# A change to a kernel

A Trainium2 kernel in raw Bass. Each change is traced through the code before it is run; then its result is given, and at the end why.

## The inputs

From the reference program:

~~~python
D_MODEL = 1024
BATCH = 1
SEQ = 256
DEPTH = 1
CHUNK = 64
Q_BLOCK = 128
EPS = 1e-6
MLA_HEADS = 8
MLA_NOPE = 64
MLA_ROPE = 32
MLA_QK = MLA_NOPE + MLA_ROPE
MLA_V = 64
MLA_Q_LORA = 384
MLA_KV_LORA = 256
ROPE_THETA = 10000.0
DIFF_HEADS = 4
DIFF_HEAD_DIM = 64
DIFF_V = 2 * DIFF_HEAD_DIM
REL_BUCKETS = 32
REL_MAX_DIST = 128
MIX_WIDTH = MLA_HEADS * MLA_V + DIFF_HEADS * DIFF_V
IN_WIDTHS = (MLA_Q_LORA, MLA_KV_LORA, MLA_ROPE,
             DIFF_HEADS * 2 * DIFF_HEAD_DIM, DIFF_HEADS * 2 * DIFF_HEAD_DIM, DIFF_HEADS * DIFF_V)
IN_WIDTH = sum(IN_WIDTHS)
IN_SPLITS = np.cumsum(IN_WIDTHS)[:-1].tolist()
N_GROUPS = 4
EXPERTS_PER_GROUP = 4
N_EXPERTS = N_GROUPS * EXPERTS_PER_GROUP
TOP_K = 2
D_EXPERT = 512
DEPTH_2 = 2
N_META = 16
CHUNK_2 = 128
PAD = CHUNK_2 - N_META
CONV_A_WIDTH = D_MODEL
CONV_A_K = 3
SSD_HEAD_DIM = 64
SSD_HEADS = D_MODEL // SSD_HEAD_DIM
SSD_INNER = SSD_HEADS * SSD_HEAD_DIM
SSD_GROUPS = 4
SSD_STATE = 128
SSD_CONV_K = 4
RET_HEADS = 4
def setup_inputs(seed=0):
    out = dict(first_inputs(seed))
    for name, value in second_inputs(seed + 1).items():
        if name != "x":
            out[name + "_2"] = value
    return out
def setup_inputs(seed=0):
    import zlib
    import numpy as np
    out = dict(_drawn_inputs(seed))
    spreads = {}
    factors = {'mla_cq_g': 8.0,
     'mla_ckv_g': 3.457,
     'mla_q_g': 7.144,
     'mla_k_g': 6.988,
     'diff_q_g': 4.896,
     'diff_k_g': 6.652,
     'b_rg': 22.204,
     'b_re': 45.457,
     'ssd_conv_b_2': 2.92,
     'ssd_norm_2': 31.898,
     'norm_ffn_post_2': 3.184,
     'diff_subln_g': 3.257,
     'norm_mix_post_2': 2.767}
    for name, (base, spread) in spreads.items():
        noise = np.random.default_rng([zlib.crc32(name.encode()), seed]).standard_normal(out[name].shape)
        drawn = base * np.exp(spread * noise) if base else spread * noise
        out[name] = __import__('jax').numpy.asarray(drawn.astype(out[name].dtype))
    for name, factor in factors.items():
        out[name] = (out[name] * factor).astype(out[name].dtype)
    return out
~~~

## The kernel

This version passes the check below. Parts that the changes do not touch are left out, as marked.

~~~python
import math
from contextlib import ExitStack
import numpy as np
import concourse.bass as bass
from concourse import mybir
F32 = mybir.dt.float32
F32R = mybir.dt.float32r
I32 = mybir.dt.int32
ACT = mybir.ActivationFunctionType
ALU = mybir.AluOpType
AX_X = mybir.AxisListType.X
D = 1024
SEQ = 256
EPS = 1e-6
KT = D // 128
LAYERS = 2
# ... lines 17 to 23 left out
D_FF = 2816
# ... lines 25 to 27 left out
STRIP = {0: (0, T), 2: (T, 128), 1: (T + 128, 256)}
# ... lines 29 to 31 left out
UNIT = KT * UNIT_COLS
SLOTS = 6
LAYER_SLOTS = 5
GEMM_BANKS = 3
class Signal:
    def __init__(self, sem, per=0, base=0):
        self.sem, self.per, self.base, self.n = sem, per, base, 0
    def at(self, rnd, n):
        return rnd * self.per + (self.base + n) if self.per else self.base + n
# ... lines 41 to 43 left out
    def tick(self, ins, signal):
        ins.then_inc(signal.sem, 1)
        signal.n += 1
        self.last = (signal, signal.n)
        return ins
# ... lines 49 to 52 left out
    def __init__(self, plan, unit, sub, count, bank, start, stop, freer, tokens=None, k0=0):
        self.index, self.unit, self.sub, self.count = len(plan.groups), unit, sub, count
        self.bank, self.start, self.stop, self.freer, self.tokens, self.k0 = bank, start, stop, freer, tokens, k0
        self.freed = 0
        self.before = None
# ... lines 58 to 60 left out
        self.groups, self.units, self.banks = [], [], 0
# ... lines 62 to 64 left out
        self.xbc = hop(2 * SSD_GROUPS + KT, "act")
        self.z = hop(KT, "dve")
        self.conv = hop(3 * KT, "acd")
        self.gate, self.up = [], []
        self.gate.append(hop(KT, "act"))
        self.up.append(hop(KT, "dve"))
        self.ret_q = hop(KT, "dve")
        self.ret_k = hop(KT, "dve")
        self.ret_v = self.rows(4)
# ... lines 74 to 76 left out
        self.sb_q = hop(KT, "act")
        self.sb_k = hop(KT, "act")
        self.sb_v = self.rows(4)
        for _ in range(2):
# ... lines 81 to 85 left out
        for _ in range(KT // 2):
# ... lines 87 to 97 left out
        self.mixer_split = sorted({g.unit for part in (self.xbc, self.z, self.conv, self.ret_q, self.ret_k, self.ret_v, self.ret_g,
                                                       self.sb_q, self.sb_k, self.sb_v, *self.gate,
                                                       self.up[2], self.up[3], self.out) for g in part})
        self.split_from = self.ff[0][0].unit
        self.split_units = len(self.units) - self.split_from
        self.first_use, self.last_use = {}, {}
# ... lines 104 to 106 left out
        self.slot = {u: (u % LAYER_SLOTS, u // LAYER_SLOTS + 1) for u in range(len(self.units))}
# ... lines 108 to 132 left out
        for _ in range(units):
# ... lines 134 to 160 left out
def second_signals(s, signal, plan):
# ... lines 162 to 172 left out
    s.mix_high = signal("mix_high", len(plan.mixer_split))
    s.mix_low = signal("mix_low", len(plan.mixer_split))
# ... lines 175 to 188 left out
    s.xbc = signal("xbc", 16)
# ... lines 190 to 200 left out
    s.y_ready = signal("y_ready", 3)
    s.merged = signal("merged", N_BRANCH * KT)
    s.y_high = signal("y_high", 2)
    s.y_low = signal("y_low", 2)
# ... lines 205 to 232 left out
def second_tensor(pe, nc, m, s, plan, L):
    def group(g, x, arriving=None):
        split, high, low = g.unit - plan.split_from, m.high[(g.unit - plan.split_from) % 3], s.weight_low
        if g.unit in plan.mixer_split:
            split = plan.mixer_split.index(g.unit)
            high, low = m.mixer_high[split], s.mix_low
        slot, n = plan.slot[g.unit]
        if g.index == plan.first_use[g.unit]:
            if split >= 0:
                pe.wait_ge(low.sem, low.at(L, split + 1))
            else:
                pe.wait_ge(m.landed[slot].sem, m.landed[slot].at(L, 16 * n))
# ... lines 245 to 247 left out
        w = m.slots[slot]
        for k in range(g.count):
# ... lines 250 to 252 left out
            if split >= 0 and g.tokens is not None:
                t0, n = g.tokens
                at = k * UNIT_COLS
                ins = split_product(nc, m.gemm[g.bank][:, 0:UNIT_COLS], (x[0][:, k, t0:t0 + 128], x[1][:, k, t0:t0 + 128]),
                                    (high[:, at:at + UNIT_COLS], m.slots_low[slot][:, at:at + UNIT_COLS]), first, last)
            elif split >= 0:
                at = k * UNIT_COLS + g.sub
                ins = split_product(nc, m.gemm[g.bank][:, 0:T], (high[:, at:at + 128], m.slots_low[slot][:, at:at + 128]),
# ... lines 261 to 266 left out
    def tick(ins, signal):
        ins.then_inc(signal.sem, 1)
        signal.n += 1
# ... lines 270 to 288 left out
    for g in plan.xbc:
        group(g, hn, s.input_low if g is plan.xbc[0] else None)
# ... lines 291 to 307 left out
    pe.wait_ge(s.xbc.sem, s.xbc.at(L, 16))
# ... lines 309 to 334 left out
    side = list(plan.gate[0]) + list(plan.up[0])
    spread(0)
    for h in range(SSD_HEADS):
# ... lines 338 to 340 left out
        if h == KT:
            pe.wait_ge(s.y_ready.sem, s.y_ready.at(L, 1))
        group(g, hn if h < KT else m.ya)
# ... lines 344 to 346 left out
        elif h % 2 == 0:
            pe.wait_ge(s.pair_done.sem, s.pair_done.at(L, h // 2 - 1))
        keyed = strips(m.work[:, 8 + h % 2, :], 0)
        at, r = 1024 + 512 * (h // 2 % 2), 64 * (h % 2)
# ... lines 351 to 355 left out
    for g in plan.ret_q:
# ... lines 357 to 361 left out
    for g in plan.ret_k + plan.ret_v + plan.ret_g:
        group(g, hn)
    side = list(plan.gate[1]) + list(plan.up[1])
    for h in range(RET_HEADS):
# ... lines 366 to 376 left out
        for g in side[4 * h:4 * h + 4]:
            if g is plan.up[1][0]:
                pe.wait_ge(s.y_ready.sem, s.y_ready.at(L, 2))
            group(g, hn if g in plan.gate[1] else m.yb)
# ... lines 381 to 383 left out
        else:
            pe.wait_ge(s.act_free.sem, s.act_free.at(L, plan.ret_v[-1].freed))
# ... lines 386 to 393 left out
    for g in plan.sb_q:
        group(g, hn)
    pe.wait_ge(s.ret_out.sem, s.ret_out.at(L, RET_HEADS))
    for h in range(RET_HEADS):
        ins = total([m.ya[:, 2 * h + i, :] for i in range(2)], m.quad[:, 512 * h:512 * h + T])
    tick(ins, s.stat)
    for g in plan.sb_k:
# ... lines 401 to 405 left out
    for g in plan.sb_v:
        group(g, hn)
    def sb_scores(h):
        if h:
            pe.wait_ge(s.sb_read.sem, s.sb_read.at(L, h))
        else:
            pe.wait_ge(s.act_free.sem, s.act_free.at(L, plan.sb_v[-1].freed))
# ... lines 413 to 439 left out
    side = list(plan.gate[2]) + list(plan.up[2])
    sb_scores(0)
    for h in range(SB_HEADS + 2):
        if h < SB_HEADS:
            for g in side[2 * h:2 * h + 2]:
                if g is plan.up[2][0]:
                    pe.wait_ge(s.y_low.sem, s.y_low.at(L, 1))
                group(g, hn if g in plan.gate[2] else (m.yc_high, m.ya_low))
# ... lines 448 to 452 left out
    for g in plan.gate[3]:
        group(g, hn)
    pe.wait_ge(s.y_low.sem, s.y_low.at(L, 2))
    for g in plan.up[3]:
# ... lines 457 to 477 left out
def second_scalar(act, nc, m, s, plan, L):
    own = Own(act)
    tick, settle = own.tick, lambda: own.settle(L)
    f = nc.scalar.activation
    def done(g):
        act.wait_ge(s.gemm.sem, s.gemm.at(L, g.index + 1))
    def root(n_stat, source, out, scale):
        act.wait_ge(s.stat.sem, s.stat.at(L, n_stat))
        tick(f(out, source, ACT.Sqrt, bias=m.eps[:, 0:1], scale=scale), s.std)
# ... lines 487 to 494 left out
    def mixer_high():
        n = len(mixer_highs)
        unit = plan.mixer_split[n]
        mixer_highs.append(unit)
        slot, nth = plan.slot[unit]
        act.wait_ge(m.landed[slot].sem, m.landed[slot].at(L, 16 * nth))
        if unit >= 3:
            act.wait_ge(s.gemm.sem, s.gemm.at(L, plan.last_use[unit - 3] + 1))
        tick(f(m.mixer_high[n], m.slots[slot][:, :], ACT.Copy), s.mix_high)
    def seen(g):
        whole = g.unit if plan.last_use[g.unit] <= g.index else g.unit - 1
        while len(mixer_highs) < len(plan.mixer_split) and plan.mixer_split[len(mixer_highs)] <= whole + 3:
            mixer_high()
    mixer_high()
    root(1, m.single[:, 0:T], m.root[:, :], 1.0 / D)
    mixer_high()
    mixer_high()
    for pair in range(KT // 2):
        act.wait_ge(s.input_whole.sem, s.input_whole.at(L, pair + 1))
        tick(f(m.hn_high[:, 2 * pair:2 * pair + 2, :], m.hn[:, 2 * pair:2 * pair + 2, :], ACT.Copy), s.input_high)
    def conv_tanh(j):
        act.wait_ge(s.conv_done.sem, s.conv_done.at(L, j + 1))
        if j >= 2:
            act.wait_ge(s.xbc.sem, s.xbc.at(L, j - 1))
        tick(f(m.ctanh[:, j % 2, :], m.conv[:, j % 3, :], ACT.Tanh), s.conv_tanh)
    for j, g in enumerate(plan.xbc):
# ... lines 521 to 523 left out
        tick(f(m.cpad[:, j % 4, SSD_K - 1:SSD_K - 1 + T], bank(g), ACT.Copy), s.act_free)
        if j:
            conv_tanh(j - 1)
        seen(g)
# ... lines 528 to 538 left out
        tick(f(out, bank(g), ACT.Tanh, scale=0.5), s.act_step if g.freer == "dve" else s.act_free)
    for j, g in enumerate(plan.z):
# ... lines 541 to 544 left out
        seen(g)
    for t in range(KT):
# ... lines 547 to 550 left out
        tick(f(m.cc[:, t % 2, :], bank(g), ACT.Copy), s.act_free)
        seen(g)
    seen(plan.conv[-1])
    def gate(n, t):
        if n:
            act.wait_ge(s.merged.sem, s.merged.at(L, KT * (n - 1) + t + 1))
        gate_tanh(plan.gate[n][t], m.th[:, t, :])
        seen(plan.gate[n][t])
    for h in range(SSD_HEADS):
# ... lines 560 to 565 left out
        if h < KT:
            gate(0, h)
        else:
            seen(plan.up[0][h - KT])
    act.wait_ge(s.y_raw.sem, s.y_raw.at(L, 1))
    tick(f(m.th[:, :, :], m.yb[:, :, :], ACT.Square), s.squared)
    for g in plan.ret_q:
        seen(g)
    root(2, m.quad[:, :].rearrange("p (g t) -> p g t", g=4)[:, :, 0:T], m.ssd_root[:, :, :], 1.0 / (D // SSD_GROUPS))
    def copy_rows(g, out, u):
        done(g)
        b = KEYS.index(g.tokens)
        tick(f(out[0:g.tokens[1], b, UNIT_COLS * u:UNIT_COLS * (u + 1)], m.gemm[g.bank][0:g.tokens[1], 0:UNIT_COLS], ACT.Copy), s.act_free)
    for g in plan.ret_k:
        seen(g)
    for i, g in enumerate(plan.ret_v):
        copy_rows(g, m.rv, i // 3)
        seen(g)
    for t, g in enumerate(plan.ret_g):
# ... lines 585 to 588 left out
        seen(g)
    side = list(plan.gate[1]) + list(plan.up[1])
# ... lines 591 to 600 left out
    for h in range(RET_HEADS):
        if h + 1 < RET_HEADS:
            ret_decay(h + 1)
        for g in side[4 * h:4 * h + 4]:
            if g in plan.gate[1]:
                gate(1, plan.gate[1].index(g))
            else:
                seen(g)
        act.wait_ge(s.ret_mixed.sem, s.ret_mixed.at(L, h + 1))
        if h == 0:
            act.wait_ge(s.gemm.sem, s.gemm.at(L, plan.up[0][-1].index + 1))
        tick(f(m.ya[:, 2 * h:2 * h + 2, :], m.quad[:, 1024:2048].rearrange("p (e t) -> p e t", e=2)[:, :, 0:T], ACT.Copy), s.ret_out)
    for t, g in enumerate(plan.sb_q):
        done(g)
        if t == 0:
            act.wait_ge(s.y_ready.sem, s.y_ready.at(L, 2))
        tick(f(m.sq[:, t, :], bank(g), ACT.Copy), s.act_free)
        seen(g)
    act.wait_ge(s.centred.sem, s.centred.at(L, 1))
    tick(f(m.th[:, :, :], m.ya[:, :, :], ACT.Square), s.squared)
    for t, g in enumerate(plan.sb_k):
        done(g)
        tick(f(m.sk[:, t, :], bank(g), ACT.Copy), s.act_free)
        seen(g)
    root(4, m.quad[:, :].rearrange("p (g t) -> p g t", g=4)[:, :, 0:T], m.ret_root[:, :, :], 1.0 / RET_D)
    for i, g in enumerate(plan.sb_v):
        copy_rows(g, m.sv, i // 3)
        seen(g)
    act.wait_ge(s.y_ready.sem, s.y_ready.at(L, 3))
    tick(f(m.yc_high[:, :, :], m.ya[:, :, :], ACT.Copy), s.y_high)
    scale = SB_D ** -0.5
    side = list(plan.gate[2]) + list(plan.up[2])
    for h in range(SB_HEADS + 2):
        if h < SB_HEADS:
            act.wait_ge(s.sb_scored.sem, s.sb_scored.at(L, h + 1))
            if h >= 2:
# ... lines 637 to 648 left out
            tick(ins, s.sb_log)
            for g in side[2 * h:2 * h + 2]:
                if g in plan.gate[2]:
                    gate(2, plan.gate[2].index(g))
                else:
                    seen(g)
        if 1 <= h <= SB_HEADS:
            act.wait_ge(s.sb_logw.sem, s.sb_logw.at(L, h))
            for a, b in zip(halves(m.work[:, (h - 1) % 2, :], 0), halves(m.work[:, 6 + (h - 1) % 2, :], 0)):
                ins = f(a, b, ACT.Exp)
            tick(ins, s.sb_exped)
        if h >= 2:
            act.wait_ge(s.sb_mixed.sem, s.sb_mixed.at(L, h - 1))
            if h == 2:
                act.wait_ge(s.gemm.sem, s.gemm.at(L, plan.up[1][-1].index + 1))
            tick(f(m.yb[:, h - 2, :], m.single[:, 0:T], ACT.Copy), s.sb_out)
    settle()
    tick(f(m.yd_high[:, :, :], m.yb[:, :, :], ACT.Copy), s.y_high)
    for t in range(KT):
        gate(3, t)
    for t in range(KT):
        seen(plan.up[3][t])
        if t % 2:
            act.wait_ge(s.merged.sem, s.merged.at(L, (N_BRANCH - 1) * KT + t + 1))
            tick(f(m.merged_high[:, t - 1:t + 1, :], m.merged[:, t - 1:t + 1, :], ACT.Copy), s.merged_high)
    def widths(groups, first=0):
        for t, g in enumerate(groups, first):
            done(g)
            tick(f(m.th[:, t, :], bank(g), ACT.Square), s.width_squared)
            tick(f(m.mix[:, t, :], bank(g), ACT.Copy), s.act_free)
            seen(g)
    widths(plan.out)
    def high(n):
        if n >= plan.split_units:
            return
        unit = plan.split_from + n
        slot, nth = plan.slot[unit]
        act.wait_ge(m.landed[slot].sem, m.landed[slot].at(L, 16 * nth))
        if n >= 3:
            act.wait_ge(s.gemm.sem, s.gemm.at(L, plan.last_use[unit - 3] + 1))
        size = plan.units[unit]
        tick(f(m.high[n % 3][:, 0:size], m.slots[slot][:, 0:size], ACT.Copy), s.weight_high)
# ... lines 691 to 696 left out
    for pair in range(KT // 2):
        act.wait_ge(s.ffn_whole.sem, s.ffn_whole.at(L, pair + 1))
        tick(f(m.ffn_high[:, 2 * pair:2 * pair + 2, :], m.hn[:, 2 * pair:2 * pair + 2, :], ACT.Copy), s.ffn_high)
    for j, four in enumerate(plan.ff):
# ... lines 701 to 709 left out
        at = 2 * j % 4
        tick(f(m.ff_high[:, 2 * j:2 * j + 2, :], m.ff_products[:, at:at + 2, :], ACT.Copy), s.ff_high)
# ... lines 712 to 717 left out
def second_vector(v, nc, m, s, plan, L):
    own = Own(v)
    tick, settle = own.tick, lambda: own.settle(L)
    ts, stt, tt = nc.vector.tensor_scalar, nc.vector.scalar_tensor_tensor, nc.vector.tensor_tensor
    def par(name, i=0, rows=128):
        at = PAR_AT[name][0] + i
        return m.par[0:rows, at:at + 1]
    def done(g):
        v.wait_ge(s.gemm.sem, s.gemm.at(L, g.index + 1))
# ... lines 727 to 732 left out
    def rms_norm(n_std, gain, whole, has_high, high, has_low, low):
# ... lines 734 to 736 left out
        for pair in range(KT // 2 + 1):
            if pair < KT // 2:
                for k in (2 * pair, 2 * pair + 1):
                    tick(stt(m.hn[:, k, :], m.h[:, k, :], par(gain, k), m.root[:, :], ALU.mult, ALU.mult), whole if k % 2 else s.dve_step)
            if pair:
# ... lines 742 to 748 stand in the diff
            v.wait_ge(s.conv_tanh.sem, s.conv_tanh.at(L, j - 2))
        out, x = m.conv[:, j % 3, :], m.cpad[:, j % 4, :]
        tick(ts(out, x[:, 0:T], m.half[:, j * SSD_K:j * SSD_K + 1], m.half[:, 16 * SSD_K + j:16 * SSD_K + j + 1], ALU.mult, ALU.add), s.dve_step)
# ... lines 752 to 755 left out
    def silu(j):
        v.wait_ge(s.conv_tanh.sem, s.conv_tanh.at(L, j + 1))
        tick(stt(m.xc[:, j, :], m.ctanh[:, j % 2, :], 1.0, m.conv[:, j % 3, :], ALU.add, ALU.mult), s.xbc)
    settle()
    for j in range(16):
# ... lines 761 to 766 stand in the diff
    tick(ts(m.dt_arg[:, :], m.single[0:16, 0:T], par("ssd_dt_bias", 0, 16), None, ALU.add), s.dt_range)
    v.wait_ge(s.dt_log.sem, s.dt_log.at(L, 1))
    tick(stt(m.dt[:, :], m.dt_arg[:, :], 0.0, m.dt_log[:, :], ALU.max, ALU.add), s.dve_step)
    settle()
    tick(ts(m.dt_arg[:, :], m.dt[:, :], m.ea[:, 0:1], -1.0, ALU.mult, ALU.mult), s.dve_step)
    settle()
    tick(nc.vector.tensor_tensor_scan(m.acs[:, :], m.ones_row[:, 0:T], m.dt_arg[:, :], 0.0, ALU.mult, ALU.add), s.decay_sum)
# ... lines 774 to 779 stand in the diff
        done(gx)
        u, y = m.upad[:, t % 2, :], m.conv[:, t % 2, :]
        tick(tt(u[:, CONV_K - 1:CONV_K - 1 + T], m.cc[:, t % 2, :], bank(gx), ALU.mult), s.dve_free)
        settle()
        tick(ts(y, u[:, 0:T], par("conv_a", t * CONV_K), None, ALU.mult), s.dve_step)
        for i in range(1, CONV_K):
            settle()
            tick(stt(y, u[:, i:i + T], par("conv_a", t * CONV_K + i), y, ALU.mult, ALU.add), s.dve_step)
# ... lines 788 to 793 stand in the diff
                tick(ts(m.neg_acs[0:n, b, :], m.single[0:n, 32 * b:32 * b + 16], -1.0, None, ALU.mult), s.dve_step)
                ins = nc.vector.tensor_copy(m.dt_col[0:n, b, :], m.single[0:n, 32 * b + 16:32 * b + 32])
                tick(ins, s.columns if b == 2 else s.dve_step)
    settle()
    tick(nc.vector.tensor_copy(m.flag[:, 0:1], m.ones[:, 0:1]), s.y_ready)
# ... lines 799 to 813 left out
        out, at = strips(m.work[:, 4 + h % 2, :], 0), 512 * (h % 2)
# ... lines 815 to 817 left out
    def merge(n, t):
        g = plan.up[n][t]
        done(g)
        v.wait_ge(s.act_free.sem, s.act_free.at(L, plan.gate[n][t].freed))
# ... lines 822 to 830 left out
        at = 1024 + 512 * (j % 2)
# ... lines 832 to 836 left out
    for h in range(SSD_HEADS):
# ... lines 838 to 842 left out
        for i, (a, b, c) in enumerate(zip(halves(m.work[:, 8 + h % 2, :], 0), halves(m.work[:, 6 + h % 2, :], 0), halves(m.work[:, h // 4, :], 0))):
            tick(tt(a, b, c, ALU.mult), s.weighted if i else s.dve_step)
        if h % 2 == 0 and h:
# ... lines 846 to 851 stand in the diff
        done(first)
        tick(tt(out[:, t, :], bank(first), m.cos, ALU.mult), s.dve_step)
        tick(tt(a, bank(first), m.sin, ALU.mult), s.dve_free)
# ... lines 855 to 857 left out
        settle()
        tick(tt(out[:, t, :], out[:, t, :], b, ALU.subtract), s.dve_step)
        tick(tt(out[:, t + 1, :], out[:, t + 1, :], a, ALU.add), s.ret_rotated)
# ... lines 861 to 866 stand in the diff
    for t in range(KT):
# ... lines 868 to 876 stand in the diff
        v.wait_ge(s.ret_decay.sem, s.ret_decay.at(L, h + 1))
        if h >= 2:
# ... lines 879 to 891 stand in the diff
        tick(stt(m.ya[:, t, :], m.ya[:, t, :], 0.5, m.rg[:, t, :], ALU.mult, ALU.mult), s.dve_step)
    settle()
    for t in range(KT):
# ... lines 895 to 900 stand in the diff
        n, gap, q = (halves(m.work[:, i + h % 2, :], 0) for i in (2, 4, 6))
        v.wait_ge(s.sb_abs.sem, s.sb_abs.at(L, h + 1))
        for a, b in zip(n, z):
# ... lines 904 to 915 left out
        for i, (a, b, c) in enumerate(zip(q, z, n)):
            tick(stt(a, b, scale, c, ALU.mult, ALU.subtract), s.sb_read if i else s.dve_step)
    def sb_subtract(h):
        v.wait_ge(s.sb_summed.sem, s.sb_summed.at(L, h + 1))
        for i, (a, b) in enumerate(zip(halves(m.work[:, 6 + h % 2, :], 0), halves(m.quad, 1024 + PSUM_AT))):
            tick(tt(a, a, b, ALU.subtract), s.sb_logw if i else s.dve_step)
# ... lines 922 to 927 left out
    for h in range(SB_HEADS + 2):
# ... lines 929 to 932 left out
        if 1 <= h <= SB_HEADS:
            settle()
            sb_subtract(h - 1)
# ... lines 936 to 952 stand in the diff
        settle()
        v.wait_ge(s.act_free.sem, s.act_free.at(L, (plan.out[-1] if n_std == 4 else plan.down[-1][2][1]).freed))
        for pair in range(KT // 2 + 1):
# ... lines 956 to 964 left out
    def low(n):
        if n >= plan.split_units:
            return
        unit = plan.split_from + n
        slot, size = plan.slot[unit][0], plan.units[unit]
        v.wait_ge(s.weight_high.sem, s.weight_high.at(L, n + 1))
        tick(tt(m.slots_low[slot][:, 0:size], m.slots[slot][:, 0:size], m.high[n % 3][:, 0:size].bitcast(F32), ALU.subtract), s.weight_low)
# ... lines 972 to 976 left out
    for j, four in enumerate(plan.ff):
        at = 2 * j % 4
# ... lines 979 to 989 left out
        v.wait_ge(s.ff_high.sem, s.ff_high.at(L, j + 1))
        both = slice(2 * j, 2 * j + 2)
        tick(tt(m.ff_low[:, both, :], m.ff_products[:, at:at + 2, :], m.ff_high[:, both, :].bitcast(F32), ALU.subtract), s.ff_low)
# ... lines 993 to 1004 stand in the diff
        slot = u % LAYER_SLOTS
        if u >= LAYER_SLOTS:
            sp.wait_ge(s.gemm.sem, s.gemm.at(L, plan.last_use[u - LAYER_SLOTS] + 1))
        else:
            sp.wait_ge(s.gemm.sem, s.gemm.at(L, m.before[slot]))
        src = weights[bass.ds(L * len(plan.units) + u, 1), :, 0:size].rearrange("u p n -> p (u n)")
        sp.dma_start(m.slots[slot][:, 0:size], src).then_inc(m.landed[slot].sem, 16)
# ... lines 1012 to 1016 left out
N_GROUPS, PER_GROUP = 4, 4
EXPERTS = N_GROUPS * PER_GROUP
D_EXPERT = 512
# ... lines 1020 to 1042 left out
class MoePlan:
    def __init__(self):
        self.units, self.first_of = [], []
        for p in range(PAIRS):
            self.first_of.append(len(self.units))
            self.units += [(p, kind, half) for kind in ("gate", "up") for half in range(2)]
# ... lines 1049 to 1051 left out
        self.at = {u: n for n, u in enumerate(self.units)}
    def highs_beside(self, p):
        after = self.first_of[p + 1] + MOE_HIGHS if p + 1 < PAIRS else len(self.units)
# ... lines 1055 to 1058 left out
class FirstPlan:
    def __init__(self):
# ... lines 1061 to 1063 left out
        for i in range(9):
            self.w_in.append(self.add(UNIT))
        self.w_uq = [self.add(3 * 384) for _ in range(2)]
# ... lines 1067 to 1069 left out
        self.w_o = [self.add(UNIT) for _ in range(4)]
        self.last_use = {}
    def add(self, size):
        self.units.append(size)
# ... lines 1074 to 1076 left out
    def signals(self):
        order = []
        for u in range(8):
            order.append(("ada", u, self.ada[u]))
        for i in range(9):
            for t in range(2):
                order.append(("w_in", 2 * i + t, self.w_in[i]))
# ... lines 1084 to 1089 left out
def first_sync(sp, nc, m, s, first, units):
    at = 0
    for u, size in enumerate(first.units):
        if u >= SLOTS:
            sp.wait_ge(s.gemm_first.sem, first.last_use[u - SLOTS] + 1)
        sp.dma_start(m.slots[u % SLOTS][:, 0:size], units[u, :, 0:size]).then_inc(m.landed_first[u % SLOTS].sem, 16)
def expert_sync(sp, nc, m, s, first, moe, units, slot_index):
# ... lines 1097 to 1099 left out
    for n, (p, kind, half) in enumerate(moe.units):
        slot = n % SLOTS
        if n < SLOTS:
            behind = max(u for u in range(len(first.units)) if u % SLOTS == slot)
            sp.wait_ge(s.gemm_first.sem, first.last_use[behind] + 1)
        else:
            sp.wait_ge(s.gemm_moe.sem, s.gemm_moe.at(0, n - SLOTS + 1))
        block, e = p // PER_GROUP, p % PER_GROUP
        row = {"gate": 0, "up": 2, "down": 4}[kind] + half
        if block < N_GROUPS:
# ... lines 1110 to 1115 left out
        sp.dma_start(m.slots[slot][:, :], src).then_inc(m.landed_moe[slot].sem, 16)
ADA_BESIDE = ((4, 2), (2, 2))
def first_tensor(pe, nc, m, s, first):
    index = {(kind, i): n for n, (kind, i, _) in enumerate(first.order)}
    seen = set()
    def weights(unit):
        if unit not in seen:
            seen.add(unit)
            pe.wait_ge(m.landed_first[unit % SLOTS].sem, 16 * (unit // SLOTS + 1))
        return m.slots[unit % SLOTS]
    def tick(ins, signal):
        ins.then_inc(signal.sem, 1)
        signal.n += 1
# ... lines 1129 to 1201 left out
    def more_ada(n):
        for _ in range(min(n, len(rest))):
# ... lines 1204 to 1235 left out
        at = 512 * (i % 2)
# ... lines 1237 to 1301 left out
    before, whole, hot = m.strict[:, STRIP[1][0]:STRIP[1][0] + 128], m.ones[:, :], m.hot_group
    nc.tensor.matmul(m.single[:, 64:68], before, hot[:, 0, :], start=True, stop=True)
    nc.tensor.matmul(m.single[:, 68:72], whole, hot[:, 0, :], start=True, stop=False)
    nc.tensor.matmul(m.single[:, 68:72], before, hot[:, 1, :], start=False, stop=True)
    nc.tensor.matmul(m.single[:, 72:76], whole, hot[:, 0, :], start=True, stop=False)
    tick(nc.tensor.matmul(m.single[:, 72:76], whole, hot[:, 1, :], start=False, stop=True), s.ranked)
# ... lines 1308 to 1310 left out
    for n in range(GATHERS):
# ... lines 1312 to 1317 left out
        elif n >= GEMM_BANKS:
            pe.wait_ge(s.h2_low.sem, 1 if n < GEMM_BANKS + 2 else 2)
        tiles = [(n // KT, n % KT, 0, slice(0, 512))] if n < 16 else [((n - 16) // 2, 4 * (n % 2) + i, 128 * i, slice(512, ROOM)) for i in range(4)]
        for part, k, at, places in tiles:
# ... lines 1322 to 1333 left out
def expert_tensor(pe, nc, m, s, moe):
# ... lines 1335 to 1340 left out
    def weights(n):
        return m.moe_high[n % MOE_HIGHS], m.slots_low[n % SLOTS]
    def wide(p, kind, out):
        block = p // PER_GROUP
        for half in range(2):
# ... lines 1346 to 1348 left out
            for k in range(4):
                at = 512 * k
                ins = product(out, [m.slotted(block, part)[:, 4 * half + k, :] for part in range(2)],
# ... lines 1352 to 1360 left out
    def down(p):
        block, e = p // PER_GROUP, p % PER_GROUP
        if e == 0 and block >= 2:
            pe.wait_ge(s.y_slots_low.sem, block - 1)
        pe.wait_ge(s.turned_low.sem, p + 1)
        for half in range(2):
# ... lines 1367 to 1369 left out
            for k in range(2):
                for cols in range(2):
                    at = 1024 * k + 512 * cols
                    ins = product(m.y_slots(block)[:, 512 * cols:512 * cols + 512], [part[:, 2 * half + k, :] for part in (m.hid_high, m.hid_low)],
                                  (high[:, at:at + 512], low[:, at:at + 512]), e + half + k == 0, e == 3 and half * k == 1)
            ins.then_inc(s.gemm_moe.sem, 1)
    def scatter(t, blocks):
        out = m.scatter_bank(t // 2)[:, 256 * (t % 2):256 * (t % 2) + 256]
        for block in blocks:
            for part in range(2):
                ins = nc.tensor.matmul(out, m.slotted_rows(block, part)[:, 128 * t:128 * t + 128], m.place_t[:, block, :],
                                       start=(block + part + t % 2 == 0), stop=(block == BLOCKS - 1 and part == 1), skip_group_check=True)
        return ins
    gathered_wait(pe, s)
    for p in range(PAIRS):
        if p:
            pe.wait_ge(s.moe_product.sem, p)
        wide(p, "gate", m.gemm[0])
        if p:
            turn(p - 1)
        else:
            pe.wait_ge(s.gates_ready.sem, 1)
            for block in range(BLOCKS):
                for b in range(2):
                    nc.tensor.matmul(m.single[:, 80 + 4 * block:84 + 4 * block], m.place[:, b, 128 * block:128 * block + 128].bitcast(F32), m.hot1[:, b, :],
# ... lines 1395 to 1398 left out
        wide(p, "up", m.gemm[1])
# ... lines 1400 to 1412 left out
def moe_high(act, nc, m, s, moe, n):
# ... lines 1414 to 1416 left out
    nc.scalar.activation(m.moe_high[n % MOE_HIGHS], m.slots[n % SLOTS][:, :], ACT.Copy).then_inc(s.moe_high.sem, 1)
def expert_scalar(act, nc, m, s, moe):
    f = nc.scalar.activation
    def turned_high(p):
        act.wait_ge(s.moe_turned.sem, p + 1)
        f(m.hid_high.rearrange("p a b -> p (a b)"), m.gemm[2], ACT.Copy).then_inc(s.turned_high.sem, 1)
    def y_high(block):
        act.wait_ge(s.gemm_moe.sem, s.gemm_moe.at(0, moe.at[PER_GROUP * block + 3, "down", 1] + 1))
        f(m.slotted_rows(block, 0), m.y_slots(block), ACT.Copy).then_inc(s.y_slots_high.sem, 1)
    for p in range(PAIRS):
        highs = moe.highs_beside(p)
        moe_high(act, nc, m, s, moe, highs[0])
        act.wait_ge(s.gemm_moe.sem, s.gemm_moe.at(0, moe.at[p, "gate", 1] + 1))
# ... lines 1430 to 1440 left out
def moe_low(v, nc, m, s, n):
    v.wait_ge(s.moe_high.sem, n + 1)
    nc.vector.tensor_tensor(m.slots_low[n % SLOTS][:, :], m.slots[n % SLOTS][:, :], m.moe_high[n % MOE_HIGHS].bitcast(F32), ALU.subtract).then_inc(s.moe_low.sem, 1)
def expert_vector(v, nc, m, s, moe):
    low = lambda n: moe_low(v, nc, m, s, n)
    ts, stt, tt = nc.vector.tensor_scalar, nc.vector.scalar_tensor_tensor, nc.vector.tensor_tensor
    def turned_low(p):
        v.wait_ge(s.turned_high.sem, p + 1)
        tt(m.hid_low.rearrange("p a b -> p (a b)"), m.gemm[2], m.hid_high.rearrange("p a b -> p (a b)").bitcast(F32), ALU.subtract).then_inc(s.turned_low.sem, 1)
    def y_low(block):
        v.wait_ge(s.y_slots_high.sem, block + 1)
        tt(m.slotted_rows(block, 1), m.y_slots(block), m.slotted_rows(block, 0).bitcast(F32), ALU.subtract).then_inc(s.y_slots_low.sem, 1)
    for p in range(PAIRS):
        block, e = p // PER_GROUP, p % PER_GROUP
# ... lines 1455 to 1470 left out
        v.wait_ge(s.gemm_moe.sem, s.gemm_moe.at(0, moe.at[p, "up", 1] + 1))
        v.wait_ge(s.moe_product.sem, p + 1)
        stt(hid, hid, m.slot_gates[:, 4 * block + e:4 * block + e + 1], m.gemm[1], ALU.mult, ALU.mult).then_inc(s.moe_hidden.sem, 1)
# ... lines 1474 to 1479 left out
def first_scalar(act, nc, m, s, first, moe):
    index = {(kind, i): n for n, (kind, i, _) in enumerate(first.order)}
    own = Own(act)
    tick, settle = own.tick, lambda: own.settle(0)
    f = nc.scalar.activation
    def done(kind, i):
        act.wait_ge(s.gemm_first.sem, index[kind, i] + 1)
# ... lines 1487 to 1600 left out
def first_vector(v, nc, m, s, first):
    index = {(kind, i): n for n, (kind, i, _) in enumerate(first.order)}
    own = Own(v)
    tick, settle = own.tick, lambda: own.settle(0)
    ts, stt, tt, copy = nc.vector.tensor_scalar, nc.vector.scalar_tensor_tensor, nc.vector.tensor_tensor, nc.vector.tensor_copy
# ... lines 1606 to 1610 left out
        at = PAR1_AT[name][0] + i
# ... lines 1612 to 1638 left out
    before = 15
    for i, (_, bucket) in enumerate(BUCKET_STARTS):
        tick(tt(m.steps[:, 4 * i:4 * i + 4], p1("rel_bias", 4 * bucket, 4), p1("rel_bias", 4 * before, 4), ALU.subtract), s.dve1_step)
        before = bucket
# ... lines 1643 to 1661 left out
    for half in range(2):
        v.wait_ge(s.gemm_first.sem, index["ada", 4 * half + 3] + 1)
# ... lines 1664 to 1686 left out
    def read_ada(pair):
        u = 8 + 2 * pair
        v.wait_ge(s.gemm_first.sem, index["ada", u + 1] + 1)
# ... lines 1690 to 1711 left out
    def shift_scores(i):
# ... lines 1713 to 1717 left out
        tick(stt(m.ss[:, i % 2, :], m.quad[:, 512 * (i % 2):512 * (i % 2) + SCORES], -scale, add, ALU.mult, ALU.subtract), s.scores_read)
# ... lines 1719 to 1758 left out
    for t in range(KT):
        v.wait_ge(s.gemm_first.sem, index["o", t] + 1)
# ... lines 1761 to 1780 left out
    groups = m.logits[:, :, 0:N_GROUPS]
    best(groups, m.top_group, m.hot_group)
    tick(tt(m.group_gap, groups, wide4(m.top_group), ALU.subtract), s.group_gaps)
# ... lines 1784 to 1802 left out
    for b in range(2):
        v.wait_ge(s.h2_high.sem, b + 1)
        tick(tt(m.h2t_low[:, b, :], m.quad[:, 1024 * b:1024 * b + 1024], m.h2t_high[:, b, :].bitcast(F32), ALU.subtract), s.h2_low)
# ... lines 1806 to 1816 left out
    tick(tt(m.top_gap, m.top2, m.top1, ALU.subtract), s.top_gap)
# ... lines 1818 to 1904 left out
def program(nc, units_first, units_moe, units_second, par_first, par_second, const, slot_index, positions, x, meta, out):
    plan, first, moe = LayerPlan(), FirstPlan(), MoePlan()
    first.order = first.signals()
    for n, (_, _, unit) in enumerate(first.order):
        first.last_use[unit] = n
    ctx = ExitStack()
    with ctx:
        offsets = {}
        def sb(name, shape, dt=F32):
            offsets[name] = (nc.sbuf_base + 31) // 32 * 32
            return ctx.enter_context(nc.sbuf_tensor(name, shape, dt))
# ... lines 1916 to 1927 left out
        (m.ident, m.later, m.causal, m.strict, m.lag, m.cos, m.sin, m.halves, m.rotate, m.inv_freq, m.chunks, m.first_of) = (
            const_sb[:, CONST_AT[name][0]:CONST_AT[name][1]] for name, _ in CONST_FIELDS)
        m.ones, m.eps, m.flag = sb("ones", [128, 128]), sb("eps", [128, 1]), sb("flag", [128, 32])
        m.ones_row = sb("ones_row", [16, T])
        m.slots = [sb(f"slot{i}", [128, UNIT]) for i in range(LAYER_SLOTS)]
        spare = sb("spare", [128, KT * T])
        m.slots.append(spare[:, 0:UNIT])
        m.h, m.hn = sb("h", [128, KT, T]), sb("hn", [128, KT, T])
        m.x, m.h1 = m.h[:, :, META:T], m.hn[:, :, 0:SEQ]
        m.par, m.par_all = sb("par", [128, PAR]), sb("par_all", [128, LAYERS, PAR])
        area_x, area_y, work = sb("area_x", [128, 9600]), sb("area_y", [128, 7424]), sb("work", [128, 10 * PACKED])
        ya, yb, th, merged = (sb(name, [128, KT * T]) for name in ("ya", "yb", "th", "merged"))
        m.ya, m.yb, m.th, m.merged = (Area(t).cut(KT, T) for t in (ya, yb, th, merged))
# ... lines 1941 to 1961 left out
        m.slots_low = [rounded(f"slot{i}", UNIT) for i in range(LAYER_SLOTS)] + [spare_rounded[:, 0:UNIT]]
        area_x_rounded, area_y_rounded, work_rounded, ya_rounded, yb_rounded, th_rounded, merged_rounded, hn_rounded = (
            rounded(name, cols) for name, cols in (("area_x", 9600), ("area_y", 7424), ("work", 10 * PACKED), ("ya", KT * T), ("yb", KT * T),
# ... lines 1965 to 1970 left out
        in_x, in_y = [a.cut(UNIT) for _ in range(3)], [b.cut(UNIT) for _ in range(3)]
# ... lines 1972 to 1977 left out
        a.at = v_at + 3 * 1024
        m.yc_high = a.cut(KT, T)
        m.ya_low, m.yb_low, m.merged_low = (Area(t).cut(KT, T) for t in (ya_rounded, yb_rounded, merged_rounded))
        m.mixer_high = []
        for places, first_unit, end in ((in_y, 0, plan.ret_q[0].unit), (beside_q["ret"], plan.ret_q[0].unit, plan.ret_k[0].unit),
                                        (in_x, plan.ret_k[0].unit, plan.sb_q[0].unit), (beside_q["sb"], plan.sb_q[0].unit, plan.sb_k[0].unit),
                                        (in_y, plan.sb_k[0].unit, plan.out[0].unit),
                                        (beside_out, plan.out[0].unit, len(plan.units))):
            here = [unit for unit in plan.mixer_split if first_unit <= unit < end]
            m.mixer_high += [places[n % 3] for n in range(len(here))]
# ... lines 1988 to 2004 left out
        a.at = b.at = 2048
        m.hid_high, m.hid_low = a.cut(4, 128), a.cut(4, 128)
        b.at = a.at
        m.moe_tanh, m.moe_hid = b.cut(512), b.cut(2, 512)
        whole_block = lambda block: area_x_rounded[:, 2048 * block:2048 * block + 2048] if block < N_GROUPS else in_overflow
        m.slotted_rows = lambda block, part: whole_block(block)[:, 1024 * part:1024 * part + 1024]
        m.slotted = lambda block, part: m.slotted_rows(block, part).rearrange("p (k n) -> p k n", k=KT)
# ... lines 2012 to 2018 left out
        m.sq1 = Area(ya).cut(KT, SEQ)
# ... lines 2020 to 2027 left out
        m.sin1, m.cos1, m.angle, m.angle2, m.turns = (a.cut(SEQ, rows=MLA_QK) for _ in range(5))
# ... lines 2029 to 2031 left out
        m.group_gap, m.group_exp, m.hot_group, m.in_group, m.hot1, m.hot2 = (a.cut(2, 4) for _ in range(6))
        m.top_group, m.top1, m.top2, m.top_gap, m.top_exp, m.tmp2, m.w_top1, m.w_top2 = (a.cut(2) for _ in range(8))
        m.chosen, m.tmp8, m.slot_gates, m.crowded = a.cut(4, 4), a.cut(2, 4), a.cut(4 * BLOCKS), a.cut(4)
        m.rank, m.main_start, m.to_overflow, m.over, m.dest = (a.cut(2) for _ in range(5))
# ... lines 2036 to 2039 left out
        a.at = 2 * ROOM
        m.dest_diagonal = a.cut(2, 128)
        a.at = 2 * 1024 + 2 * SEQ
# ... lines 2043 to 2049 left out
        m.y_slots = lambda block: m.quad[:, 1024 * (block % 2):1024 * (block % 2) + 1024]
        m.scatter_bank = lambda i: (m.quad[:, 1024:1536], m.quad[:, 1536:2048], m.gemm[0], m.gemm[1])[i]
        def sem(name):
            return ctx.enter_context(nc.semaphore(name))
# ... lines 2054 to 2056 left out
        def signal(name, per):
            counted.append((name, Signal(sem(name), per, base.get(name, 0))))
# ... lines 2059 to 2071 left out
        m.before = [max(i + 1 - SLOTS,
                        max(plan.last_use[u] for u in range(len(plan.units)) if u % LAYER_SLOTS == i) + 1 - len(plan.groups))
# ... lines 2074 to 2094 left out
        block = ctx.enter_context(nc.Block())
        @block.sync
        def _(sp):
            for to, of in ((m.par1, par_first), (m.x, x), (m.pos_int, positions), (const_sb[:, :], const),
                           (m.par_all[:, :, :], par_second), (m.h[:, :, 0:META], meta)):
                sp.dma_start(to, of).then_inc(m.loaded.sem, 16)
            first_sync(sp, nc, m, s, first, units_first)
            expert_sync(sp, nc, m, s, first, moe, units_moe, slot_index)
            with sp.Fori(0, LAYERS) as layer:
                second_sync(sp, nc, m, s, plan, layer, units_second)
            sp.wait_ge(s.residual.sem, s.residual.at(LAYERS, 0))
            sp.dma_start(out, m.h[:, :, META:T]).then_inc(stored, 16)
            sp.wait_ge(stored, 16)
        @block.tensor
        def _(pe):
            pe.wait_ge(m.loaded.sem, 16 * 6)
            pe.wait_ge(s.constants_set.sem, 1)
            first_tensor(pe, nc, m, s, first)
            expert_tensor(pe, nc, m, s, moe)
            with pe.Fori(0, LAYERS) as layer:
                second_tensor(pe, nc, m, s, plan, layer)
        @block.scalar
        def _(act):
            first_scalar(act, nc, m, s, first, moe)
            expert_scalar(act, nc, m, s, moe)
            with act.Fori(0, LAYERS) as layer:
                second_scalar(act, nc, m, s, plan, layer)
        @block.vector
        def _(v):
            first_vector(v, nc, m, s, first)
            expert_vector(v, nc, m, s, moe)
# ... lines 2126 to 2135 stand in the diff
    k, n = w.shape
    return w.reshape(k // 128, 128, n // cols, cols).transpose(2, 1, 0, 3).reshape(n // cols, 128, k // 128 * cols)
def columns_of(v):
    return v.reshape(-1, 128).T
def packed(fields, at, size, values):
    out = np.zeros((128, size), np.float32)
    for name, _ in fields:
# ... lines 2143 to 2171 left out
def first_units(i):
# ... lines 2173 to 2179 left out
    for u in range(9):
        order.append(w_in[u])
# ... lines 2182 to 2190 left out
def expert_units(i):
    gate, up = (i[n][0].reshape(EXPERTS, 2, 4, 128, D_EXPERT).transpose(0, 1, 3, 2, 4).reshape(EXPERTS, 2, 128, UNIT) for n in ("w_gate", "w_up"))
    down = i["w_down"][0].reshape(EXPERTS, 2, 2, 128, D).transpose(0, 1, 3, 2, 4).reshape(EXPERTS, 2, 128, UNIT)
    return np.concatenate([gate, up, down], axis=1).reshape(EXPERTS * 6, 128, UNIT)
# ... lines 2195 to 2198 left out
def second_units(i):
    at = np.concatenate([[0], np.cumsum(IN_SIZES)])
    units = []
    for l in range(LAYERS):
# ... lines 2203 to 2206 left out
        for w in (part[4], part[3], np.concatenate([a_c, a_x, a_b], axis=2).reshape(D, 3 * D), gates[0], w_branch[0],
                  part[6], part[7], part[8], part[9], gates[1], w_branch[1], part[10], part[11], part[12],
                  gates[2], w_branch[2], gates[3], w_branch[3], i["w_out_2"][l]):
            units.append(by_units(w))
        gate, up = by_units(i["w_ffn_in_2"][l][:, :D_FF]), by_units(i["w_ffn_in_2"][l][:, D_FF:])
        units.append(np.stack([gate, up], axis=1).reshape(FF_T, 128, UNIT))
        down = np.concatenate([i["w_ffn_out_2"][l], np.zeros((3 * D - D_FF, D), np.float32)])
        units.append(down.reshape(3, 8, 128, 4, UNIT_COLS).transpose(3, 0, 2, 1, 4).reshape(12, 128, UNIT))
    return np.concatenate(units)
def second_parameters(i):
    layers = []
    for l in range(LAYERS):
# ... lines 2219 to 2223 left out
        at = sum(IN_SIZES[:5])
        v["w_dt"] = i["w_in_2"][l][:, at:at + SSD_HEADS].reshape(KT, 128, SSD_HEADS).transpose(1, 0, 2).reshape(128, -1)
        layers.append(packed(PAR_FIELDS, PAR_AT, PAR, v))
# ... lines 2227 to 2261 left out
~~~

## The check

Each version is built for the chip and then run in the instruction-level simulator with its race detector on. The run must end, and the outputs must be finite and agree with the reference within bounds. A version can fail by a data race, a semaphore race, a deadlock, NaN or inf, wrong values, a read of memory that it has not written, or a refusal by the build. The simulator fills memory that was never written with NaN and refuses most reads of bytes that still belong to an earlier tile.

## Change 1, to the kernel above

~~~diff
--- before.py
+++ after.py
@@ -742,7 +742,24 @@
                 v.wait_ge(has_high.sem, has_high.at(L, pair))
                 both = slice(2 * pair - 2, 2 * pair)
                 tick(tt(low[:, both, :], m.hn[:, both, :], high[:, both, :].bitcast(F32), ALU.subtract), has_low)
+    mixer_lows = []
+    def mixer_low():
+        n = len(mixer_lows)
+        unit = plan.mixer_split[n]
+        mixer_lows.append(unit)
+        slot = plan.slot[unit][0]
+        v.wait_ge(s.mix_high.sem, s.mix_high.at(L, n + 1))
+        tt(m.slots_low[slot][:, :], m.slots[slot][:, :], m.mixer_high[n].bitcast(F32), ALU.subtract).then_inc(s.mix_low.sem, 1)
+        s.mix_low.n += 1
+    def seen(*groups):
+        for g in groups:
+            whole = g.unit if plan.last_use[g.unit] <= g.index else g.unit - 1
+            while len(mixer_lows) < len(plan.mixer_split) and plan.mixer_split[len(mixer_lows)] <= whole + 3:
+                mixer_low()
+    mixer_low()
     rms_norm(1, "norm_mix_pre", s.input_whole, s.input_high, m.hn_high, s.input_low, m.hn_low)
+    mixer_low()
+    mixer_low()
     def conv(j):
         v.wait_ge(s.act_free.sem, s.act_free.at(L, plan.xbc[j].freed))
         if j >= 3:
@@ -761,6 +778,7 @@
         conv(j)
         if j:
             silu(j - 1)
+        seen(plan.xbc[j])
     v.wait_ge(s.conv_done.sem, s.conv_done.at(L, 16))
     silu(15)
     v.wait_ge(s.dt_ready.sem, s.dt_ready.at(L, 1))
@@ -774,6 +792,7 @@
     for j, g in enumerate(plan.z):
         v.wait_ge(s.z_tanh.sem, s.z_tanh.at(L, j + 1))
         tick(stt(m.gz[:, j, :], m.ztanh[:, j % 2, :], 1.0, bank(g), ALU.add, ALU.mult), s.dve_free)
+        seen(g)
     for t in range(KT):
         gc, gx, gb = plan.conv[3 * t:3 * t + 3]
         v.wait_ge(s.act_free.sem, s.act_free.at(L, gc.freed))
@@ -788,6 +807,7 @@
         settle()
         done(gb)
         tick(tt(m.ya[:, t, :], y, bank(gb), ALU.mult), s.dve_free)
+        seen(gc, gx, gb)
         if t == 3:
             v.wait_ge(s.turned.sem, s.turned.at(L, 1))
             for b, (t0, n) in enumerate(KEYS):
@@ -846,6 +866,7 @@
             pair(h // 2 - 1)
         if h >= KT:
             merge(0, h - KT)
+        seen(plan.gate[0][h] if h < KT else plan.up[0][h - KT])
     pair(7)
     def rotate(first, second, out, t):
         a, b = m.work[:, 4, 0:T], m.work[:, 5, 0:T]
@@ -861,6 +882,7 @@
         settle()
     for h in range(RET_HEADS):
         rotate(plan.ret_q[2 * h], plan.ret_q[2 * h + 1], m.rq, 2 * h)
+        seen(plan.ret_q[2 * h], plan.ret_q[2 * h + 1])
     v.wait_ge(s.std.sem, s.std.at(L, 2))
     tick(nc.vector.reciprocal(m.ssd_root[:, :, :], m.ssd_root[:, :, :]), s.dve_step)
     settle()
@@ -868,9 +890,12 @@
         tick(stt(m.yb[:, t, :], m.yb[:, t, :], par("ssd_norm", t), m.ssd_root[:, t // 2, :], ALU.mult, ALU.mult), s.y_ready if t == KT - 1 else s.dve_step)
     for h in range(RET_HEADS):
         rotate(plan.ret_k[2 * h], plan.ret_k[2 * h + 1], m.rk, 2 * h)
+        seen(plan.ret_k[2 * h], plan.ret_k[2 * h + 1])
+    seen(*plan.ret_v)
     for t, g in enumerate(plan.ret_g):
         v.wait_ge(s.ret_tanh.sem, s.ret_tanh.at(L, t + 1))
         tick(stt(m.rg[:, t, :], m.ztanh[:, t % 2, :], 1.0, bank(g), ALU.add, ALU.mult), s.dve_free)
+        seen(g)
     settle()
     for h in range(RET_HEADS):
         v.wait_ge(s.ret_scored.sem, s.ret_scored.at(L, h + 1))
@@ -879,13 +904,16 @@
             v.wait_ge(s.ret_mixed.sem, s.ret_mixed.at(L, h - 1))
         for i, (a, b, c) in enumerate(zip(halves(m.work[:, h % 2, :], 0), halves(m.quad, PSUM_AT), halves(m.work[:, 2 + h % 2, :], 0))):
             tick(stt(a, b, RET_D ** -0.5, c, ALU.mult, ALU.mult), s.ret_weighted if i else s.dve_step)
-        if h >= 2:
-            for t in range(4 * (h - 2), 4 * (h - 2) + 4):
+        for t in range(4 * (h % 2), 4 * (h % 2) + 4):
+            if h >= 2:
                 merge(1, t)
+            seen(plan.up[1][t] if h >= 2 else plan.gate[1][t])
+    seen(*plan.sb_q)
     v.wait_ge(s.stat.sem, s.stat.at(L, 3))
     for t in range(KT):
         mean = m.quad[:, 512 * (t // 2):512 * (t // 2) + T]
         tick(stt(m.ya[:, t, :], mean, -1.0 / RET_D, m.ya[:, t, :], ALU.mult, ALU.add), s.centred if t == KT - 1 else s.dve_step)
+    seen(*plan.sb_k)
     v.wait_ge(s.std.sem, s.std.at(L, 3))
     tick(nc.vector.reciprocal(m.ret_root[:, :, :], m.ret_root[:, :, :]), s.dve_step)
     for t in range(KT):
@@ -895,6 +923,7 @@
         tick(tt(m.ya[:, t, :], m.ya[:, t, :], m.ret_root[:, t // 2, :], ALU.mult), s.y_ready if t == KT - 1 else s.dve_step)
     v.wait_ge(s.y_high.sem, s.y_high.at(L, 1))
     tick(tt(m.ya_low[:, :, :], m.ya[:, :, :], m.yc_high[:, :, :].bitcast(F32), ALU.subtract), s.y_low)
+    seen(*plan.sb_v)
     scale = SB_D ** -0.5
     def sb_logs(h):
         z, e = halves(m.quad, PSUM_AT), halves(m.work[:, h % 2, :], 0)
@@ -936,17 +965,23 @@
         if 4 <= h < SB_HEADS:
             for t in (2 * (h - 4), 2 * (h - 4) + 1):
                 merge(2, t)
+                seen(plan.up[2][t])
+        elif h < 4:
+            seen(*plan.gate[2][2 * h:2 * h + 2])
     v.wait_ge(s.y_high.sem, s.y_high.at(L, 2))
     tick(tt(m.yb_low[:, :, :], m.yb[:, :, :], m.yd_high[:, :, :].bitcast(F32), ALU.subtract), s.y_low)
+    seen(*plan.gate[3])
     def merged_low(pair):
         v.wait_ge(s.merged_high.sem, s.merged_high.at(L, pair + 1))
         both = slice(2 * pair, 2 * pair + 2)
         tick(tt(m.merged_low[:, both, :], m.merged[:, both, :], m.merged_high[:, both, :].bitcast(F32), ALU.subtract), s.merged_low)
     for t in range(KT):
         merge(3, t)
+        seen(plan.up[3][t])
         if t % 2 and t > 1:
             merged_low(t // 2 - 1)
     merged_low(KT // 2 - 1)
+    seen(*plan.out)
     def add_normed(n_std, gain):
         v.wait_ge(s.std.sem, s.std.at(L, n_std))
         tick(nc.vector.reciprocal(m.root[:, :], m.root[:, :]), s.dve_step)
@@ -993,12 +1028,6 @@
     for n in range(FF_T + 3, plan.split_units):
         low(n)
     add_normed(6, "norm_ffn_post")
-def second_pool(g, nc, m, s, plan, L):
-    for n, unit in enumerate(plan.mixer_split):
-        slot = plan.slot[unit][0]
-        g.wait_ge(s.mix_high.sem, s.mix_high.at(L, n + 1))
-        nc.gpsimd.tensor_tensor(m.slots_low[slot][:, :], m.slots[slot][:, :], m.mixer_high[n].bitcast(F32), ALU.subtract).then_inc(s.mix_low.sem, 1)
-        s.mix_low.n += 1
 ACT_STEPS, DVE_STEPS = 27, 291
 def second_sync(sp, nc, m, s, plan, L, weights):
     for u, size in enumerate(plan.units):
@@ -2126,10 +2155,6 @@
             first_end_vector(v, nc, m, s, first)
             with v.Fori(0, LAYERS) as layer:
                 second_vector(v, nc, m, s, plan, layer)
-        @block.gpsimd
-        def _(g):
-            with g.Fori(0, LAYERS) as layer:
-                second_pool(g, nc, m, s, plan, layer)
         for name, one in counted:
             assert one.n == one.per, (name, one.n, one.per)
 def by_units(w, cols=UNIT_COLS):
~~~

### Trace

1. The diff, hunk by hunk.
- Hunk 1, DVE layer start: adds `mixer_low` (waits `mix_high`, subtracts into `m.slots_low[slot]`, increments `mix_low`) and `seen`. One call goes before `rms_norm(1, ...)` and two after.
- Hunks 2 to 4: `seen` after each xbc, z and conv trip, the last before the `turned` wait.
- Hunks 5 to 7: `seen` in the SSD head loop, the ret_q and ret_k rotations, `ret_v` and `ret_g`.
- Hunk 8: `seen` in the retention loop, with `merge(1, t)` re-indexed, then `seen(*plan.sb_q)` and `seen(*plan.sb_k)`.
- Hunk 9: `seen(*plan.sb_v)` after the `y_high` wait and the `ya_low` subtraction.
- Hunk 10: `seen` for gate[2], up[2], gate[3], up[3] and out.
- Hunks 11 and 12: `second_pool` and its gpsimd block are removed.

2. Operands. The moved instruction has the same SBUF operands, starting at partition 0, and `tensor_tensor` is legal on VectorE. The Trainium skill's VectorE page warns about two SBUF inputs starting in different quadrants; both start in quadrant 0 here. `slots_low` is built by `rounded(f"slot{i}", UNIT)` under the slot's own name, so it appears to be an in-place view, as it was for the pool. No new bytes are needed.

3. Removed waits. The pool had one wait per unit, `mix_high.at(L, n + 1)`, and `mixer_low` repeats it. Could a buffer be reused before its low read? From unit 3 on, ACT rewrites a high place only after `gemm` passes `last_use[unit - 3]`, and PE reached that group through `low.at(L, split + 1)`. The read is still in the chain, so this closes.

4. Unit numbers. UNIT_COLS is 256 (UNIT is 2048, KT is 8), so a `hop(KT)` part has 4 units. The split units are xbc 0-7, z 8-11, conv 12-23, gate0 24-27, ret_q 32-35, ret_k 36-39, ret_v 40-43, ret_g 44-47, gate1 48-51, sb_q 56-59, sb_k 60-63, sb_v 64-67, gate2 68-71, and so on to out 84-87. up0 (28-31) and up1 (52-55) are outside `mixer_split`. `copy_rows(g, m.sv, i // 3)` shows three token groups per row unit, with sv columns 0 to 1023, so sb_v has 4 units and 12 groups. Later steps rely only on these parts being consecutive with 4 units in sb_v.

5. The new hazard: the pool had no other work, while VectorE is in order. A low for unit u is issued only after `seen` of the last group of u-3. Does VectorE ever wait, before that call, for something that needs u?

6. Start and xbc. Low 0 precedes the norm. ACT has a `mixer_high()` before `root(1)`, so low 0 has its high. Lows 1 and 2 follow, with ACT's highs unconditional on gemm. At j=1, `seen` asks for unit 3; ACT's j=1 trip issues high 3 after `conv_tanh(0)`, which VectorE has already fed. At j=15 the lows reach unit 10. This closes.

7. Conv. At t=0 VectorE sees groups 0 to 2, whole is 12, and it needs high 15. ACT gives that at t=1 after group 3 (unit 13), whose low exists. At t=3 whole is 17 and high 20 is needed; ACT gives it at t=4 after group 12 (unit 18, low issued at t=2). PE's lines around `turned` and `columns` are left out, so no cycle is shown there. At t=7 the lows reach 26, matching ACT's `seen(plan.conv[-1])`.

8. SSD heads. At h=1 both engines handle unit 27 after gate group 1. At h=11 whole is 29 and unit 32 follows; at h=15 they reach 34. Each of VectorE's calls comes after its own products and merge for that h. This closes on the printed lines.

9. Retention projections. ret_q trips issue 35 to 38, and ACT issues the same highs before `root(2)`, so the `std` 2 wait is reachable. ret_k issues 39 to 42. `seen(*plan.ret_v)` comes at once after it and issues 43 to 46, before any wait for what follows ret_v. This closes.

10. Retention loop. h=0 asks for 51, h=2 for 56, h=3 for 57 and 58. `merge(1, t)` runs for h=2 with t 0-3 and h=3 with t 4-7, the same trips as before. `ret_weighted` is ticked before `seen`, so PE's mixing can proceed. `seen(*plan.sb_q)` then issues 59 to 62; ACT's highs for these come in its sb_q loop, before its `centred` wait. This closes.

11. sb_k. `seen(*plan.sb_k)` ends with unit 63 whole, and the bound `whole + 3` is 66. ACT makes those highs in its sb_k loop, before `root(4)`. So lows 63 to 66 are out, and low 67 is not.

12. After that VectorE takes `std` 3, finishes `m.ya` with `s.y_ready` 3, then executes `v.wait_ge(s.y_high.sem, s.y_high.at(L, 1))`. Low 67 would be issued only in `seen(*plan.sb_v)`, two statements later. Who supplies `y_high` 1?

13. ACT's order is `for i, g in enumerate(plan.sb_v): copy_rows(g, m.sv, i // 3)`, then the `y_ready` 3 wait, then the `m.yc_high` copy ticking `s.y_high`. `copy_rows` begins with `done(g)`, a wait on `gemm` for `g.index + 1`. The last three groups, i = 9, 10, 11, use unit 67.

14. PE at the first group of unit 67 takes `split = plan.mixer_split.index(g.unit)` and `low = s.mix_low`, then `pe.wait_ge(low.sem, low.at(L, split + 1))`. That count needs low 67. VectorE is now its only producer, and VectorE is held at the `y_high` wait. ACT is held at `done` for i=9, and high 67, given at i=2, does not help. Could an earlier call have issued 67? The largest earlier `whole` is 63, giving 66, so no.

15. The cycle is VectorE on `y_high` 1, ACT on `gemm` of sb_v group 9, PE on `mix_low` for unit 67. It depends on no timing and occurs in the first layer pass. In the old code the pool supplied low 67 independently.

16. Remaining places. `seen(*plan.out)` brings the count to the full `mixer_split`, so the build-time `one.n == one.per` assertion for `mix_low` holds. The cycle is reached before those instructions run.

17. Weighing: no printed line shows an earlier race or refusal, and the sb_v cycle is certain on every schedule. The forecast is a hang with the three engines waiting on each other.

Verdict before the run: it deadlocks (chance of passing: 3 in 100).

### Result

The version deadlocked.

~~~text
DeadlockException: Deadlock detected!
simulate(): machine quiescent with 7 timeline(s) still parked — deadlock:
  Core 0: PE waits for DVE, DVE waits for ACT, ACT waits for PE.
  The program has branches, so an instruction said to be still to come may never run.
  Core 0: PE is stuck at I-8595 (RegisterAlu, just before kernel.py:1358): mix_low (Sem112) is 59 and must be >= 60. DVE I-15612 (TensorTensor, kernel.py:752) adds 1 on each pass of its loop, and DVE is stuck in that loop at I-17090; 79 more instructions would add to it.
  Core 0: DVE is stuck at I-17090 (TensorTensor, kernel.py:925): y_high (Sem141) is 0 and must be >= 1. ACT I-13600 (Activation, kernel.py:630) would add 1, but comes 9 instructions after I-13583, where ACT is stuck; 1 more instruction would add to it.
  Core 0: ACT is stuck at I-13583 (Activation, kernel.py:578): gemm (Sem100) is 329 and must be >= 330. PE I-4541 (Matmult, kernel.py:1358) adds 1 on each pass of its loop, and PE is stuck in that loop at I-8595; 251 more instructions would add to it.
  Core 0: PL is stuck at I-18080 (EventSemaphore): barrier_Pool_Activation_PE_DVE_SP_gather (Sem96) is 0 and must be >= 4. SP I-18077 (Drain, just after kernel.py:2135) would add 1, but comes 153 instructions after I-18180, where SP is stuck; 3 more instructions would add to it.
  Core 0: SP is stuck at I-18180 (FusedRegOps, just before kernel.py:1040): gemm (Sem100) is 329 and must be >= 332. PE I-4541 (Matmult, kernel.py:1358) adds 1 on each pass of its loop, and PE is stuck in that loop at I-8595; 251 more instructions would add to it.
~~~

## Trying a fix

Steps 12 to 15 found this. PE's `mix_low` 59 of 60 is missing low 67; DVE is held at `y_high` 1, and ACT at `gemm` 330 for `sb_v` group 9. The repair puts `seen(*plan.sb_v)` before that wait; the other printed `seen` calls need no move.

~~~diff
--- before.py
+++ after.py
@@ -922,7 +922,7 @@
     for t in range(KT):
         tick(tt(m.ya[:, t, :], m.ya[:, t, :], m.ret_root[:, t // 2, :], ALU.mult), s.y_ready if t == KT - 1 else s.dve_step)
+    seen(*plan.sb_v)
     v.wait_ge(s.y_high.sem, s.y_high.at(L, 1))
     tick(tt(m.ya_low[:, :, :], m.ya[:, :, :], m.yc_high[:, :, :].bitcast(F32), ALU.subtract), s.y_low)
-    seen(*plan.sb_v)
     scale = SB_D ** -0.5
     def sb_logs(h):
~~~

The moved call issues lows 67 to 70 after `y_ready` 3. ACT makes their highs inside its `sb_v` loop, before it needs `y_ready`, so PE and ACT can advance. All counts stay equal. Later, `y_high` 2 comes before ACT's gate[3] loop and so does not need low 79. The remaining risk is a hidden fault in the stick-breaking loop or the second layer, where lines are left out; it looks small. Chance of passing: 90 in 100.

The patched version passed the check.

The run confirms that the patch cures the fault in both layer passes under the simulator; it was not run on a chip. The change keeps all its lows on VectorE. The `ya_low` subtraction now queues behind lows 67 to 70, whose highs ACT makes before its `y_high` copy in any case. The printed lines show no other place to mend, and the second layer and stick-breaking loop left open in the forecast ran clean.

## Why change 1 failed

The rule is that an in-order engine may not wait for a signal whose producer needs, directly or through other engines, something that the waiting engine issues only later. It comes from the code's waits and queues. The same `y_high` lines were safe in the original kernel because `second_pool` issued low 67 on its own queue. A chip would hang too: the Trainium skill's page on debugging hangs names unsatisfiable semaphore waits as a cause (not run on a chip).

The trace in hindsight. The forecast was right. Steps 11 to 14 decided it, and they hold. `y_high` at 0 also settles that this is the first layer pass, as step 15 said. Step 7 left PE's lines around `turned` open; the run got past that point, and the patched version ran to the end, so nothing stuck there. Step 3 put its reason too widely: for units 32 to 34 and 56 to 58, `unit - 3` lies in up0 or up1, where PE waits for `m.landed` and not for `mix_low`; what orders the earlier lows there is that PE, in program order, has already waited for those of the split units before. Step 4 inferred unit counts from partly left-out code. The value 60 supports them: 28 + 20 + 12 split units come up to and including unit 67.

To carry over. When work of an independent queue moves into an in-order engine, take each wait ahead of each moved call and ask whether its producer needs, directly or through other engines, what that call would deliver.
